# A change to a kernel

A Trainium2 kernel in Tile for eight cores. Each change is traced through the code before it is run; then its result is given, and at the end why.

## The inputs

From the reference program:

~~~python
D_MODEL = 1024
BATCH = 1
SEQ = 256
DEPTH = 1
HEAD_DIM = 64
N_HEADS_NA = 8
N_HEADS_DIL = 8
D_NA = N_HEADS_NA * HEAD_DIM
D_DIL = N_HEADS_DIL * HEAD_DIM
D_MIX = D_NA + D_DIL
GRID_W = 64
NA_ROWS_MAX = 8
NA_COLS = 16
DIL_CONFIGS = ((128, 1), (512, 4), (2048, 16))
Q_BLOCK = 128
PEER_HEADS = 8
PEER_NKEYS = 128
PEER_N = PEER_NKEYS * PEER_NKEYS
PEER_DKEY = 256
PEER_TOPK = 16
PEER_TOKEN_BLOCK = 128
EPS = 1e-6
kernel_name = "hybrid_na_dilated_peer_block"
_drawn_inputs = setup_float32
def setup_float32(seed: int = 0) -> dict:
    key = jax.random.key(0)
    ks = jax.random.split(key, 16)
    f32 = jnp.float32
    L, D = DEPTH, D_MODEL
    def nrm(k, shape, std):
        return jax.random.normal(k, shape, f32) * std
    return {
        "x": nrm(ks[0], (BATCH, SEQ, D), 1.0),
        "c": nrm(ks[1], (BATCH, D), 1.0),
        "ada_w": nrm(ks[2], (L, D, 6 * D), 0.5 * D ** -0.5),
        "ada_b": nrm(ks[3], (L, 6 * D), 0.01),
        "norm1_g": 1.0 + nrm(ks[4], (L, D), 0.02),
        "w_in": nrm(ks[5], (L, D, 3 * D_MIX), D ** -0.5),
        "na_rpb": nrm(ks[6], (L, N_HEADS_NA, 2 * NA_ROWS_MAX - 1, 2 * NA_COLS - 1), 0.1),
        "out_norm_na_g": 1.0 + nrm(ks[7], (L, D_NA), 0.02),
        "out_norm_dil_g": 1.0 + nrm(ks[8], (L, D_DIL), 0.02),
        "w_out": nrm(ks[9], (L, D_MIX, D), D_MIX ** -0.5),
        "norm2_g": 1.0 + nrm(ks[10], (L, D), 0.02),
        "peer_wq": nrm(ks[11], (L, D, PEER_HEADS * PEER_DKEY), D ** -0.5),
        "peer_subkeys": nrm(ks[12], (L, 2, PEER_NKEYS, PEER_DKEY // 2), (PEER_DKEY // 2) ** -0.5),
        "peer_u": nrm(ks[13], (L, PEER_N, D), D ** -0.5),
        "peer_v": nrm(ks[14], (L, PEER_N, D), 1.0),
        "final_g": 1.0 + nrm(ks[15], (D,), 0.02),
    }
def setup_float32(seed=0):
    import zlib
    import numpy as np
    out = dict(_drawn_inputs(seed))
    spreads = {}
    factors = {'norm1_g': 4.169,
     'na_rpb': 2.865,
     'out_norm_na_g': 69.623,
     'out_norm_dil_g': 71.765,
     'final_g': 23.04,
     'norm2_g': 17.964}
    for name, (base, spread) in spreads.items():
        noise = np.random.default_rng([zlib.crc32(name.encode()), seed]).standard_normal(out[name].shape)
        drawn = base * np.exp(spread * noise) if base else spread * noise
        out[name] = __import__('jax').numpy.asarray(drawn.astype(out[name].dtype))
    for name, factor in factors.items():
        out[name] = (out[name] * factor).astype(out[name].dtype)
    return out
def setup_inputs():
    return {k: jnp.asarray(v).astype(jnp.bfloat16) for k, v in setup_float32(0).items()}
~~~

## The kernel

This version passes the check below. Parts that the changes do not touch are left out, as marked.

~~~python
from contextlib import ExitStack
import numpy as np
import ml_dtypes
import concourse.bass as bass
import concourse.tile as tile
from concourse import mybir
F32 = mybir.dt.float32
F16 = mybir.dt.float16
BF16 = mybir.dt.bfloat16
I32 = mybir.dt.int32
U16 = mybir.dt.uint16
AF = mybir.ActivationFunctionType
OP = mybir.AluOpType
AX = mybir.AxisListType
GROUPS = [list(range(8))]
NEG = -1.0e30
EPS = 1e-6
DIL_SCALE = 64.0
def input_shard_spec():
    eight = ("core_a", "core_b", "hbm")
    return {
        "c": (None, eight),
        "ada_w": (None, eight, None),
        "na_rpb": (None, eight, None, None),
        "peer_wq": (None, None, eight),
        "out_norm_na_g": (None, eight),
        "out_norm_dil_g": (None, eight),
    }
def _bias_table():
# ... lines 30 to 32 left out
    mult = (dist <= 64) * 1.0 + (dist % 4 == 0) + (dist % 16 == 0)
# ... lines 34 to 40 left out
    ok = (kc[None, :] >= c0[:, None]) & (kc[None, :] < c0[:, None] + 16)
    na = np.broadcast_to(np.where(ok, 0.0, NEG).astype(bf).view(np.uint16), (8, 128, 64))
    me = np.broadcast_to(np.eye(8).astype(bf).view(np.uint16)[:, None, :], (8, 128, 8))
    return np.ascontiguousarray(np.concatenate([dil, na, me], axis=2)).reshape(1024, 584)
def kernel(tc, ins, outs):
    nc = tc.nc
# ... lines 47 to 50 left out
    ET = mybir.EngineType
    def after(inst, dep, why="bulk load behind an exchange"):
        tc.add_manual_dep(inst.ins, dep.ins.name,
                          mybir.DependencyInfo(mybir.DependencyClass.Sync, mybir.DependencyReason.DATA), reason=why)
        return inst
    with ExitStack() as st:
        cst = st.enter_context(tc.sbuf_pool(name="cst", bufs=1))
        big = st.enter_context(tc.sbuf_pool(name="big", bufs=1))
        wk = st.enter_context(tc.sbuf_pool(name="wk", bufs=1))
        rot = st.enter_context(tc.sbuf_pool(name="rot", bufs=2))
        upl = st.enter_context(tc.sbuf_pool(name="upl", bufs=5))
        pst = st.enter_context(tc.psum_pool(name="pst", bufs=2))
        psm = st.enter_context(tc.psum_pool(name="psm", bufs=2))
        psg = st.enter_context(tc.psum_pool(name="psg", bufs=2))
        st.enter_context(tc.manual_schedule(engines={ET.PE, ET.Activation, ET.DVE, ET.SP}))
        def exchange(dst, src, **pat):
            with tc.collective(replica_groups=GROUPS, shared_outs=[dst], sems=1) as cc:
                (recv,) = cc.sems
                inc = cc.remote_dma_broadcast_einops(dst, src, remote_sem=recv, **pat)
                cc.wait_inc(recv, inc, acquire=[dst])
        def exchanges(items):
            with tc.collective(replica_groups=GROUPS, shared_outs=[i[0] for i in items], sems=len(items)) as cc:
                incs = [cc.remote_dma_broadcast_einops(d, x, remote_sem=sem, **pat)
                        for (d, x, pat), sem in zip(items, cc.sems)]
                for (d, x, pat), sem, inc in zip(items, cc.sems, incs):
                    cc.wait_inc(sem, inc, acquire=[d])
        s.preload_act_table_set("natural_log_exp_and_others")
        ct = cst.tile([128, 1], BF16, name="ct")
        sy.dma_start(out=ct[:], in_=ins["c"].rearrange("o p -> p o"))
        adaw = big.tile([128, 6144], BF16, name="adaw", tag="adaw")
        adsrc = ins["ada_w"][0]
        sy.dma_start(out=adaw[:, 0:2048], in_=adsrc[:, 0:2048])
        xa = big.tile([128, 2, 1024], BF16, name="xa", tag="r1")
        for b in range(2):
            sy.dma_start(out=xa[:, b, :], in_=ins["x"][0][128 * b:128 * b + 128, :])
        vrow = cst.tile([56, 128], BF16, name="vrow")
        sy.dma_start(out=vrow[0:48, :], in_=ins["ada_b"].rearrange("o (k p) -> (o k) p", p=128))
        sy.dma_start(out=vrow[48:56, :], in_=ins["norm1_g"].rearrange("o (k p) -> (o k) p", p=128))
        win = big.tile([128, 8, 6, 64], BF16, name="win", tag="r3")
        wsrc = ins["w_in"].rearrange("o (k p) (c n) -> p (o k) c n", p=128, n=512)
        def load_win(a):
            return [sy.dma_start(out=win[:, :, 2 * a + b, :], in_=wsrc[:, :, 3 * b + a, bass.ds(pid * 64, 64)])
                    for b in range(2)]
        win_q = load_win(0)
        xc = cst.tile([128, 2, 128], BF16, name="xc")
        dif = cst.tile([128, 128], I32, name="dif")
        g.iota(dif[:], pattern=[[1, 128]], base=0, channel_multiplier=-1)
        sumi = cst.tile([128, 128], I32, name="sumi")
        g.iota(sumi[:], pattern=[[1, 128]], base=0, channel_multiplier=1)
        zero = cst.tile([128, 256], BF16, name="zero")
        v.memset(zero[:], 0.0)
        def warm(n, pool=psg, tag="g"):
            wp = pool.tile([128, 256], F32, name="wp", tag=tag)
            for _ in range(n):
                pe.matmul(wp[:], lhsT=zero[:, 0:128], rhs=zero[:], start=True, stop=True)
        warm(6)
        identb = cst.tile([128, 128], BF16, name="identb")
        v.tensor_scalar(out=identb[:], in0=dif[:], scalar1=0, scalar2=None, op0=OP.is_equal)
        ident16 = cst.tile([128, 128], F16, name="ident16")
        v.tensor_copy(out=ident16[:], in_=identb[:])
        ones = cst.tile([128, 128], BF16, name="ones")
        v.memset(ones[:], 1.0 / 1024)
        epst = cst.tile([128, 1], F32, name="epst")
        v.memset(epst[:], EPS)
        ident64 = cst.tile([128, 128], F16, name="ident64")
        v.tensor_scalar(out=ident64[:], in0=ident16[:], scalar1=DIL_SCALE, scalar2=None, op0=OP.mult)
        vrowB = cst.tile([16, 128], BF16, name="vrowB")
        g.dma_start(out=vrowB[0:8, :], in_=ins["norm2_g"].rearrange("o (k p) -> (o k) p", p=128))
        g.dma_start(out=vrowB[8:16, :], in_=ins["final_g"].rearrange("(k p) -> k p", p=128))
        og = cst.tile([128, 1], BF16, name="og")
        g.dma_start(out=og[0:64, :], in_=ins["out_norm_na_g"].rearrange("o p -> p o"))
        g.dma_start(out=og[64:128, :], in_=ins["out_norm_dil_g"].rearrange("o p -> p o"))
        par = cst.tile([16, 128], I32, name="par")
        g.iota(par[:], pattern=[[0, 128]], base=0, channel_multiplier=1)
        iota7 = cst.tile([128, 128], I32, name="iota7")
        g.iota(iota7[:], pattern=[[1, 128]], base=0, channel_multiplier=0)
        code = cst.tile([128, 78], I32, name="code")
# ... lines 128 to 130 left out
        iotaA = cst.tile([128, 16, 16], F16, name="iotaA")
        g.iota(iotaA[:], pattern=[[1, 16], [0, 16]], base=0, channel_multiplier=0,
               allow_small_or_imprecise_dtypes=True)
        sg = cst.tile([128, 1], F32, name="sg")
        v.tensor_scalar(out=sg[:], in0=ct[:], scalar1=-1.0, scalar2=80.0, op0=OP.mult, op1=OP.min)
        s.activation(out=sg[:], in_=sg[:], func=AF.Exp)
        v.tensor_scalar(out=sg[:], in0=sg[:], scalar1=1.0, scalar2=None, op0=OP.add)
        v.reciprocal(out=sg[:], in_=sg[:])
        sc16 = cst.tile([128, 1], F16, name="sc16")
        v.tensor_tensor(out=sc16[:], in0=sg[:], in1=ct[:], op=OP.mult)
        def rpow(dst, ss):
            t = rot.tile(list(ss.shape), F32, name="lnt")
            s.activation(out=t[:], in_=ss, func=AF.Ln, bias=epst[0:ss.shape[0], :])
            s.activation(out=dst, in_=t[:], func=AF.Exp, scale=-0.5)
        def over_t(ap, n=8):
            return ap.unsqueeze(2).broadcast_to([128, n, 32])
        def over_k(ap, n=8):
            return ap.unsqueeze(1).broadcast_to([128, n, 32])
        warm(6, pst, "t")
        ssx = cst.tile([128, 2, 2], F32, name="ssx")
        ss1 = cst.tile([128, 2], F32, name="ss1")
        r0 = cst.tile([128, 2], F32, name="r0")
        diag = wk.tile([128, 2, 128], F16, name="diag")
        def modulate(lo, n, act=False):
            ps = psm.tile([128, n], F32, name="mps", tag="m")
            for f in range(n):
                fc = 128 * (lo + f)
                pe.matmul(ps[:, f:f + 1], lhsT=adaw[:, fc:fc + 128], rhs=sc16[:], start=True, stop=True)
            mine = wk.tile([128, n], F32, name="mymod%d" % lo)
            got = s.activation(out=mine[:], in_=ps[:], func=AF.Copy) if act else v.tensor_copy(out=mine[:], in_=ps[:])
            parts = wk.tile([128, 8, n], F32, name="mod8_%d" % lo)
            return got, parts, (parts[:], mine[:], dict(repeat="R p f -> S p R f"))
        def mod_sum(dst, parts, lo, n):
            v.tensor_reduce(out=dst, in_=parts[:].rearrange("p r f -> p f r"), axis=AX.X, op=OP.add)
            return v.tensor_tensor(out=dst, in0=dst, in1=vec[:, lo:lo + n], op=OP.add)
        got_my, parts1, m_exchange = modulate(0, 16)
        exchanges([m_exchange])
        junk = big.tile([128, 2, 1024], BF16, name="junk", tag="wout")
        for b in range(2):
            s.activation(out=junk[:, b, 0:512], in_=xa[:, b, 0:512], func=AF.Square, accum_out=ssx[:, b, 0:1])
            v.scalar_tensor_tensor(out=junk[:, b, 512:1024], in0=xa[:, b, 512:1024], scalar=1.0, in1=xa[:, b, 512:1024],
                                   op0=OP.mult, op1=OP.mult, accum_out=ssx[:, b, 1:2])
        vec = cst.tile([128, 72], F32, name="vec")
        vps = pst.tile([128, 56], BF16, name="vps", tag="t")
        warm(6, psm, "m")
        pe.transpose(vps[:], vrow[:], identb[0:56, 0:56])
        warm(5, psm, "m")
        v.tensor_tensor(out=ss1[:], in0=ssx[:, :, 0], in1=ssx[:, :, 1], op=OP.add)
        s.activation(out=ss1[:], in_=ss1[:], func=AF.Ln, bias=epst[:], scale=1.0 / 1024)
        s.activation(out=r0[:], in_=ss1[:], func=AF.Exp, scale=-0.5)
        modA = cst.tile([128, 16], F32, name="modA")
        v.tensor_copy(out=vec[:, 0:56], in_=vps[:])
        for b in range(2):
            v.tensor_scalar(out=diag[:, b, :], in0=identb[:], scalar1=r0[:, b:b + 1], scalar2=None, op0=OP.mult)
        mod_sum(modA[:], parts1, 0, 16)
        A1 = cst.tile([128, 8], F32, name="A1")
        v.scalar_tensor_tensor(out=A1[:], in0=modA[:, 8:16], scalar=1.0, in1=vec[:, 48:56], op0=OP.add, op1=OP.mult)
        xTp = [(psm if j % 2 == 0 else psg).tile([128, 2, 256], F32, name="xTp%d" % j, tag="s" if j % 2 == 0 else "g")
               for j in range(4)]
        CK = (0, 2, 1, 3, 4, 6, 5, 7)
        for k in CK:
            for b in range(2):
                pe.matmul(xTp[k // 2][:, k % 2, 128 * b:128 * b + 128], lhsT=xa[:, b, 128 * k:128 * k + 128],
                          rhs=diag[:, b, :], start=True, stop=True)
        rpb = cst.tile([128, 6, 64], BF16, name="rpb")
        rh = ins["na_rpb"].rearrange("a b c d -> (a b c d)")
# ... lines 197 to 201 left out
        bias = big.tile([128, 584], U16, name="bias", tag="bias")
# ... lines 203 to 205 left out
        namask = bias[:, 512:576].bitcast(BF16)
        myhot = bias[:, 576:584].bitcast(BF16)
        sy.dma_start(out=adaw[:, 2048:5120], in_=adsrc[:, 2048:5120])
        sy.dma_start(out=xc[:], in_=ins["x"][0][:, bass.ds(pid * 128, 128)].rearrange("(b p) d -> p b d", p=128))
        wcol = cst.tile([128, 8, 128], BF16, name="wcol")
        wo = ins["w_out"].rearrange("o (h k p) n -> h p (o k) n", h=2, p=64)
        for h in range(2):
            sy.dma_start(out=wcol[64 * h:64 * h + 64, :, :], in_=wo[h][:, :, bass.ds(pid * 128, 128)])
        hT = big.tile([128, 8, 256], F16, name="hT", tag="r2")
        for k in CK:
            i = xTp[k // 2][:, k % 2, :]
            if (k // 2) % 2 == 0:
                hT_inst = v.tensor_scalar(out=hT[:, k, :], in0=i, scalar1=A1[:, k:k + 1], scalar2=modA[:, k:k + 1],
                                          op0=OP.mult, op1=OP.add)
            else:
                s.activation(out=hT[:, k, :], in_=i, func=AF.Identity, scale=A1[:, k:k + 1], bias=modA[:, k:k + 1])
        v.tensor_scalar(out=sumi[:], in0=sumi[:], scalar1=127, scalar2=None, op0=OP.bitwise_and)
        flip = cst.tile([128, 128], BF16, name="flip")
        v.tensor_scalar(out=flip[:], in0=sumi[:], scalar1=63, scalar2=None, op0=OP.is_equal)
        blk = cst.tile([128, 2], BF16, name="blk")
        v.memset(blk[:, 0:2], 0.0)
        v.memset(blk[0:64, 0:1], 1.0 / 512)
        v.memset(blk[64:128, 1:2], 1.0 / 512)
        iotaT = cst.tile([128, 128, 16], F16, name="iotaT")
        iota_inst = g.iota(iotaT[:], pattern=[[1, 128], [0, 16]], base=0, channel_multiplier=0,
               allow_small_or_imprecise_dtypes=True)
        tc.add_manual_dep(iota_inst.ins, hT_inst.ins.name,
                          mybir.DependencyInfo(mybir.DependencyClass.NoSync, mybir.DependencyReason.DATA),
                          reason="not ahead of the exchanges")
        sps = [[(psm if h == 0 else psg).tile([128, 256], F32, name="sp%d%d" % (h, b), tag="s" if h == 0 else "g")
                for b in range(2)] for h in range(2)]
        pps = [psm.tile([128, 256], F32, name="pp%d" % j, tag="m") for j in range(2)]
        qk = [wk.tile([128, 256], F16, name="qk%d" % j) for j in range(2)]
        vv = wk.tile([128, 2, 128], F16, name="vv")
        oT = wk.tile([128, 256], F16, name="oT")
        def project(j):
            for k in CK:
                pe.matmul(pps[j][:], lhsT=win[:, k, 2 * j:2 * j + 2, :].rearrange("p a b -> p (a b)"), rhs=hT[:, k, :],
                          start=(k == CK[0]), stop=(k == CK[7]))
            if j == 0:
                s.activation(out=qk[0][:], in_=pps[0][:], func=AF.Copy, scale=0.125)
            else:
                v.tensor_copy(out=qk[1][:], in_=pps[1][:])
        v_evac = [pst.tile([128, 128], F32, name="ppv", tag="t") for _ in range(2)]
        def project_v(b):
            for k in range(8):
                pe.matmul(v_evac[b][:], lhsT=hT[:, k, 128 * b:128 * b + 128],
                          rhs=win[:, k, 4:6, :].rearrange("p a b -> p (a b)"), start=(k == 0), stop=(k == 7))
        rpbm = cst.tile([128, 6, 64], BF16, name="rpbm")
        v.tensor_tensor(out=rpbm[:], in0=rpb[:], in1=namask.unsqueeze(1).broadcast_to([128, 6, 64]), op=OP.add)
        project(0)
        project(1)
        for b in range(2):
            pe.matmul(sps[1][b][:], lhsT=ident64[:], rhs=dilb[:, b, :], start=True, stop=False)
        for b in range(2):
            pe.matmul(sps[0][b][:], lhsT=flip[:], rhs=rpbm[:, 2 - 2 * b:6 - 2 * b, :].rearrange("p a b -> p (a b)"),
                      start=True, stop=False)
        for h in (1, 0):
            for b in range(2):
                pe.matmul(sps[h][b][:], lhsT=qk[0][64 * h:64 * h + 64, 128 * b:128 * b + 128],
                          rhs=qk[1][64 * h:64 * h + 64, :], start=False, stop=True)
        for b in range(2):
            project_v(b)
        ps_, sms = {}, {}
        for h in (1, 0):
            for b in range(2):
                mx = wk.tile([128, 1], F32, name="mx%d%d" % (h, b))
                v.tensor_reduce(out=mx[:], in_=sps[h][b][:], axis=AX.X, op=OP.max, negate=True)
                p = wk.tile([128, 256], F16, name="p%d%d" % (h, b))
                sm = wk.tile([128, 1], F32, name="sm%d%d" % (h, b))
                s.activation(out=p[:], in_=sps[h][b][:], func=AF.Exp, bias=mx[:], accum_out=sm[:])
                ps_[h, b], sms[h, b] = p, sm
        ptps = {}
        def recip(h, b):
            v.reciprocal(out=sms[h, b][:], in_=sms[h, b][:])
        def scale_p(h, b):
            p = ps_[h, b]
            v.tensor_scalar(out=p[:], in0=p[:], scalar1=sms[h, b][:], scalar2=None, op0=OP.mult)
        recip(1, 0)
        recip(1, 1)
# ... lines 286 to 293 left out
        for h in (1, 0):
            ptps[h] = pst.tile([128, 2, 256], F16, name="ptp", tag="t")
# ... lines 296 to 298 left out
        pTs = [wk.tile([128, 2, 256], F16, name="pT%d" % h) for h in range(2)]
        s.activation(out=pTs[1][:], in_=ptps[1][:], func=AF.Copy)
        v.tensor_copy(out=pTs[0][:], in_=ptps[0][:])
        ops = psm.tile([128, 256], F32, name="ops", tag="s")
        _, parts2, m2_exchange = modulate(16, 24, True)
        vpsB = psm.tile([128, 16], BF16, name="vpsB", tag="m")
        pe.transpose(vpsB[:], vrowB[:], identb[0:16, 0:16])
        for h in (1, 0):
            for kb in range(2):
                pe.matmul(ops[64 * h:64 * h + 64, :], lhsT=vv[:, kb, 64 * h:64 * h + 64], rhs=pTs[h][:, kb, :],
                          start=(kb == 0), stop=(kb == 1))
        warm(3)
        ogf = cst.tile([128, 1], F32, name="ogf")
        v.tensor_copy(out=ogf[:], in_=og[:])
        v.tensor_scalar(out=oT[:], in0=ops[:], scalar1=ogf[:], scalar2=None, op0=OP.mult)
        sqo = wk.tile([128, 256], BF16, name="sqo")
        s.activation(out=sqo[:], in_=ops[:], func=AF.Square)
        ssp = psm.tile([2, 256], F32, name="ssp", tag="m")
        pe.matmul(ssp[:], lhsT=blk[:], rhs=sqo[:], start=True, stop=True)
        ssb = wk.tile([2, 256], BF16, name="ssb")
        v.tensor_copy(out=ssb[:], in_=ssp[:])
        oall = big.tile([128, 8, 256], F16, name="oall", tag="r0")
        ss16 = wk.tile([16, 256], BF16, name="ss16")
        exchanges([m2_exchange, (oall[:], oT[:], dict(repeat="R p f -> S p R f")),
                   (ss16[:], ssb[:], dict(repeat="R p f -> S (R p) f"))])
        wq = big.tile([128, 8, 256], BF16, name="wq", tag="wq")
        sy.dma_start(out=wq[:], in_=ins["peer_wq"].rearrange("o (k p) n -> p (o k) n", p=128))
        subk = cst.tile([128, 2, 128], BF16, name="subk")
        sy.dma_start(out=subk[:], in_=ins["peer_subkeys"].rearrange("o q n d -> n (o q) d"))
        Uq = [upl.tile([128, 4, 1024], BF16, name="uq") for _ in range(4)]
        us = ins["peer_u"].rearrange("o (a b) d -> a (o b) d", a=128)
        vs = ins["peer_v"].rearrange("o (a b) d -> a (o b) d", a=128)
        bulk = []
        def load_rows(dst, src, il, dep=None):
            d = sy.dma_start(out=dst[:, il % 4, :], in_=src[:, bass.ds(pid * 16 + il, 1), :])
            if dep is not None:
                after(d, dep)
            if len(bulk) >= 3:
                after(d, bulk[-3], "paced bulk load")
            bulk.append(d)
        for il in range(4):
            load_rows(Uq[il // 4], us, il)
        v.tensor_copy(out=vec[:, 56:72], in_=vpsB[:])
        xcp = pst.tile([128, 2, 128], BF16, name="xcp", tag="t")
        for b in range(2):
            pe.transpose(xcp[:, b, :], xc[:, b, :], identb[:])
        xcT = wk.tile([128, 256], BF16, name="xcT")
        v.tensor_copy(out=xcT[:], in_=xcp[:].rearrange("p b t -> p (b t)"))
        sel = cst.tile([16, 2, 128], BF16, name="sel")
        v.tensor_scalar(out=par[:], in0=par[:], scalar1=1, scalar2=None, op0=OP.bitwise_and)
        for h in range(2):
            v.tensor_scalar(out=sel[:, h, :], in0=par[:], scalar1=h, scalar2=None, op0=OP.is_equal)
        one8 = cst.tile([8, 128], BF16, name="one8")
        got_o = v.memset(one8[:], 1.0)
        for il in range(4, 9):
            load_rows(Uq[il // 4], us, il, got_o if il == 4 else None)
        modB = cst.tile([128, 24], F32, name="modB")
        mod_sum(modB[:], parts2, 16, 24)
        G1, SH2, SC2 = modB[:, 0:8], modB[:, 8:16], modB[:, 16:24]
        mine2 = wk.tile([128, 2, 8], F32, name="mine2")
        A2 = mine2[:, 1, :]
        v.scalar_tensor_tensor(out=A2, in0=SC2, scalar=1.0, in1=vec[:, 56:64], op0=OP.add, op1=OP.mult)
        v.tensor_copy(out=mine2[:, 0, :], in_=G1)
        v.tensor_tensor(out=mine2[:], in0=mine2[:], in1=myhot.unsqueeze(1).broadcast_to([128, 2, 8]), op=OP.mult)
        own2 = cst.tile([128, 2], F32, name="own2")
        v.tensor_reduce(out=own2[:], in_=mine2[:], axis=AX.X, op=OP.add)
        h2n = wk.tile([128, 8, 264], F16, name="h2n")
        v.tensor_copy(out=h2n[:, :, 256], in_=SH2)
        UT = big.tile([128, 16, 8, 128], BF16, name="UT")
        gl = big.tile([128, 16, 256], F16, name="gl")
        done_t = [0]
        Vq = []
        def load_v(i):
            t = upl.tile([128, 4, 1024], BF16, name="uq")
            for il in range(4 * i, 4 * i + 4):
                load_rows(t, vs, il)
            Vq.append(t)
        wide = [True]
        uts = []
        def u_transposes_pe(il):
            done_t[0] = il + 1
            for hf in range(2):
                pool, tag = (psg, "g") if wide[0] and il % 2 else (pst, "t")
                ut = pool.tile([128, 4, 128], BF16, name="ut", tag=tag)
                for c in range(4):
                    cc_ = 4 * hf + c
                    pe.transpose(ut[:, c, :], Uq[il // 4][:, il % 4, 128 * cc_:128 * cc_ + 128], identb[:])
                uts.append((il, hf, ut))
        def u_evac(ev):
            for e in ev:
                il, hf, ut = uts.pop(0)
                if e == "v":
                    v.tensor_copy(out=UT[:, il, 4 * hf:4 * hf + 4, :], in_=ut[:])
                else:
                    s.activation(out=UT[:, il, 4 * hf:4 * hf + 4, :], in_=ut[:], func=AF.Copy)
                if hf and il % 4 == 3 and il // 4 < 3:
                    late_v.append(il // 4 + 1)
        def u_transposes(ev, upto):
            while done_t[0] < upto:
                u_transposes_pe(done_t[0])
                u_evac(ev)
        late_v = []
        u_transposes("ss", 1)
        warm(2, psm, "s")
        yps = [psm.tile([128, 256], F32, name="yps%d" % h, tag="s") for h in range(2)]
        rps = [psm.tile([128, 256], F32, name="rps%d" % h, tag="m") for h in range(2)]
        for h in range(2):
            pe.matmul(rps[h][:], lhsT=sel[:, h, :], rhs=ss16[:], start=True, stop=True)
        for k in range(8):
            for h in range(2):
                sl = slice(64 * h, 64 * h + 64)
                pe.matmul(yps[h][:], lhsT=wcol[sl, k, :], rhs=oall[sl, k, :], start=(k == 0), stop=(k == 7))
        r1 = wk.tile([128, 2, 256], F32, name="r1", tag="w2a")
        for h in range(2):
            rpow(r1[:, h, :], rps[h][:])
        x2 = wk.tile([128, 256], F32, name="x2")
        for h in range(2):
            v.scalar_tensor_tensor(out=r1[:, h, :], in0=yps[h][:], scalar=own2[:, 0:1], in1=r1[:, h, :],
                                   op0=OP.mult, op1=OP.mult)
            v.tensor_tensor(out=x2[:], in0=r1[:, h, :], in1=xcT[:] if h == 0 else x2[:], op=OP.add)
        h2o = wk.tile([128, 256], F16, name="h2o")
        sq2 = wk.tile([128, 256], BF16, name="sq2")
        v.tensor_tensor(out=sq2[:], in0=x2[:], in1=x2[:], op=OP.mult)
        u_transposes("ss", 3)
        s.activation(out=h2o[:], in_=x2[:], func=AF.Copy, scale=own2[:, 1:2])
        u_transposes_pe(3)
        ss2p = psm.tile([1, 256], F32, name="ss2p", tag="m")
        pe.matmul(ss2p[:], lhsT=ones[:, 0:1], rhs=sq2[:], start=True, stop=True)
        ss2b = wk.tile([1, 256], BF16, name="ss2b")
        got_h = v.tensor_copy(out=ss2b[:], in_=ss2p[:])
        h2T = big.tile([128, 8, 256], F16, name="h2T", tag="r1")
        u_evac("sv")
        ss8 = wk.tile([8, 256], BF16, name="ss8")
        xnew = wk.tile([128, 8, 32], F32, name="xnew")
        exchanges([(h2T[:], h2o[:], dict(repeat="R p f -> S p R f")),
                   (ss8[:], ss2b[:], dict(repeat="R p f -> S (R p) f")),
                   (xnew[:], x2[:], dict(rearrange="R p (S t) -> S p R t"))])
        for il in range(9, 16):
            load_rows(Uq[il // 4], us, il, got_h if il == 9 else None)
        sy.dma_start(out=adaw[:, 5120:6144], in_=adsrc[:, 5120:6144])
        def a_block(il):
            ap_ = psm.tile([128, 257], F32, name="ap", tag="m")
            for c in range(8):
                pe.matmul(ap_[:], lhsT=UT[:, il, c, :], rhs=h2n[:, c, 0:257], start=(c == 0), stop=(c == 7))
            ub = rot.tile([128, 1], F32, name="ub")
            s.activation(out=ub[:], in_=ap_[:, 256:257], func=AF.Copy)
            s.activation(out=gl[:, il, :], in_=ap_[:, 0:256], func=AF.Gelu, bias=ub[:])
        load_v(0)
        skT = cst.tile([128, 2, 128], BF16, name="skT")
        skp = pst.tile([128, 2, 128], BF16, name="skp", tag="t")
        for q in range(2):
            pe.transpose(skp[:, q, :], subk[:, q, :], identb[:])
        v.tensor_copy(out=skT[:], in_=skp[:])
        qbp = psg.tile([128, 2], F32, name="qbp", tag="g")
        for q in range(2):
            for c in range(8):
                pe.matmul(qbp[:, q:q + 1], lhsT=wq[:, c, 128 * q:128 * q + 128], rhs=h2n[:, c, 256:257],
                          start=(c == 0), stop=(c == 7))
        qb = cst.tile([128, 2], F32, name="qb")
        v.tensor_copy(out=qb[:], in_=qbp[:])
        u_transposes("sv", 6)
        r2 = wk.tile([128, 256], F16, name="r2")
        r2p = psm.tile([128, 256], F32, name="r2p", tag="m")
        pe.matmul(r2p[:], lhsT=one8[:], rhs=ss8[:], start=True, stop=True)
        rpow(r2[:], r2p[:])
        s.preload_act_table_set("gelu_and_others")
        qT = wk.tile([128, 2, 256], F16, name="qT")
        qf = wk.tile([128, 2, 256], F32, name="qf", tag="w2b")
        for q in range(2):
            pp = psm.tile([128, 256], F32, name="pq", tag="s")
            for c in range(8):
                pe.matmul(pp[:], lhsT=wq[:, c, 128 * q:128 * q + 128], rhs=h2T[:, c, :], start=(c == 0), stop=(c == 7))
            o = qT[:, q, :].rearrange("p (h r t) -> p r h t", h=2, r=8)
            v.tensor_tensor(out=qf[:, q, :], in0=pp[:], in1=r2[:], op=OP.mult)
            v.tensor_scalar(out=o, in0=qf[:, q, :].rearrange("p (r h t) -> p r h t", h=2, t=16), scalar1=qb[:, q:q + 1],
                            scalar2=None, op0=OP.add)
        g.tensor_tensor(out=h2n[:, 5:8, 0:256], in0=h2T[:, 5:8, :], in1=r2[:].unsqueeze(1).broadcast_to([128, 3, 256]),
                        op=OP.mult)
        v.tensor_tensor(out=h2n[:, 0:5, 0:256], in0=h2T[:, 0:5, :], in1=r2[:].unsqueeze(1).broadcast_to([128, 5, 256]),
                        op=OP.mult)
        u_transposes("ss", 8)
        wide[0] = False
        scp = psm.tile([128, 2, 2, 128], F32, name="scp", tag="s")
        for q in range(2):
            for b in range(2):
                pe.matmul(scp[:, q, b, :], lhsT=qT[:, q, 128 * b:128 * b + 128], rhs=skT[:, q, :], start=True, stop=True)
        ge = wk.tile([128, 2, 16], F32, name="ge")
        def route():
            scs = wk.tile([128, 4, 128], I32, name="scs", tag="w2c")
            v.scalar_tensor_tensor(out=scs[:], in0=scp[:].rearrange("p q b n -> p (q b) n").bitcast(I32), scalar=-128,
                                   in1=iota7[:].unsqueeze(1).broadcast_to([128, 4, 128]),
                                   op0=OP.bitwise_and, op1=OP.bitwise_or)
            top = wk.tile([128, 2, 2, 16], F32, name="top")
            topf = top[:].rearrange("p q b a -> p (q b) a")
            x0 = scs[:].bitcast(F32)
            x1 = wk.tile([128, 4, 128], F32, name="x1", tag="w2a")
# ... lines 495 to 500 left out
            tix = wk.tile([128, 4, 16], I32, name="tix")
            v.tensor_scalar(out=tix[:], in0=topf.bitcast(I32), scalar1=127, scalar2=None, op0=OP.bitwise_and)
            tixb = wk.tile([128, 4, 16, 16], F16, name="tixb", tag="w2d")
            g.tensor_copy(out=tixb[:], in_=tix[:].unsqueeze(3).broadcast_to([128, 4, 16, 16]))
            cand = wk.tile([128, 2, 78], F32, name="cand")
            for (o, a0, na, nb) in ((0, 0, 2, 16), (32, 2, 2, 5), (42, 4, 12, 3)):
                v.tensor_tensor(out=cand[:, :, o:o + na * nb].rearrange("p b (x y) -> p b x y", y=nb),
                                in0=top[:, 0, :, a0:a0 + na].unsqueeze(3).broadcast_to([128, 2, na, nb]),
                                in1=top[:, 1, :, 0:nb].unsqueeze(2).broadcast_to([128, 2, na, nb]), op=OP.add)
            ci = cand[:].bitcast(I32)
            v.scalar_tensor_tensor(out=ci, in0=ci, scalar=-256, in1=code[:].unsqueeze(1).broadcast_to([128, 2, 78]),
                                   op0=OP.bitwise_and, op1=OP.bitwise_or)
            best = wk.tile([128, 2, 16], F32, name="best")
            c1 = wk.tile([128, 2, 78], F32, name="c1")
# ... lines 515 to 518 left out
            for b in range(2):
                v.max(out=best[:, b, 8:16], in_=c1[:, b])
            v.tensor_tensor(out=ge[:], in0=best[:], in1=best[:, :, 0:1].broadcast_to([128, 2, 16]), op=OP.subtract)
            pa = wk.tile([128, 2, 2, 16], I32, name="pa")
            bi = best[:].bitcast(I32)
            v.tensor_scalar(out=pa[:, 0], in0=bi, scalar1=4, scalar2=15, op0=OP.logical_shift_right,
                            op1=OP.bitwise_and)
            v.tensor_scalar(out=pa[:, 1], in0=bi, scalar1=15, scalar2=None, op0=OP.bitwise_and)
            paf = wk.tile([128, 4, 16], F16, name="paf")
            v.tensor_copy(out=paf[:], in_=pa[:].rearrange("p q b j -> p (q b) j"))
            gd = wk.tile([128, 2, 16], F32, name="gd")
            return paf, gd, tixb
        def route2(paf, gd, tixb):
            v.tensor_scalar(out=gd[:], in0=ge[:], scalar1=-1.0, scalar2=1.0, op0=OP.mult, op1=OP.add)
            eq = wk.tile([128, 4, 16, 16], F16, name="eq", tag="w2b")
# ... lines 534 to 539 left out
            gz = wk.tile([128, 2], F32, name="gz")
# ... lines 541 to 544 left out
            pk = wk.tile([128, 2, 3, 16], F16, name="pk")
# ... lines 546 to 550 left out
        def send_route(pk):
            pkp = pst.tile([48, 256], F16, name="pkp", tag="t")
            for b in range(2):
                pe.transpose(pkp[:, 128 * b:128 * b + 128], pk[:, b].rearrange("p a b -> p (a b)"), ident16[:])
            pks = wk.tile([48, 8, 2, 16], F16, name="pks")
            v.tensor_copy(out=pks[:], in_=pkp[:].rearrange("p (b s t) -> p s b t", b=2, s=8))
            rt = wk.tile([128, 3, 32], F16, name="rt")
            exchange(rt[:], pks[:].rearrange("p s b t -> p (s b t)"),
                     rearrange="R (k j) (S t) -> S (R j) k t", sizes=dict(k=3))
            return rt
        ohs = big.tile([128, 2, 2, 128, 16], F16, name="ohs", tag="wout")
        eh = wk.tile([128, 8, 32], F16, name="eh")
        el = wk.tile([128, 16, 32], F16, name="el")
        def one_hots(b, rt):
            v.tensor_tensor(out=ohs[:, b, 0], in0=rt[:, 0, 16 * b:16 * b + 16].unsqueeze(1).broadcast_to([128, 128, 16]),
                            in1=iotaT[:], op=OP.is_equal)
            if b == 0:
                loi = wk.tile([128, 32], I32, name="loi")
                v.tensor_copy(out=loi[:], in_=rt[:, 1, :])
                v.tensor_scalar(out=loi[:], in0=loi[:], scalar1=15, scalar2=None, op0=OP.bitwise_and)
                lo = wk.tile([128, 32], F16, name="lo")
                v.tensor_copy(out=lo[:], in_=loi[:])
                hi = wk.tile([128, 32], F16, name="hi")
# ... lines 574 to 585 left out
        gss = [big.tile([128, 128, 16], F16, name="gs%d" % b, tag="r%d" % b) for b in range(2)]
        def gate_matrix(b, tqs, ev):
            gs = gss[b]
            for tq in tqs:
                gp = psg.tile([128, 4, 128], F32, name="gp", tag="g")
# ... lines 591 to 600 left out
            gr = big.tile([128, 8, 16, 16], F16, name="gr%d" % b, tag="r%d" % (2 + b))
# ... lines 602 to 604 left out
        W = big.tile([128, 16, 256], F16, name="W")
        Wv = W[:].rearrange("p i (r h t) -> p i r h t", h=2, t=16)
        glv = gl[:].rearrange("p i (r h t) -> p i r h t", h=2, t=16)
        def weigh(iq, b, gr):
            sl = slice(4 * iq, 4 * iq + 4)
            v.tensor_tensor(out=Wv[:, sl, :, b, :], in0=gr[:, :, sl, :].rearrange("p r i t -> p i r t"),
                            in1=glv[:, sl, :, b, :], op=OP.mult)
        def flush_v():
            while late_v:
                load_v(late_v.pop(0))
        flush_v()
        parts_r = route()
        for il in range(4):
# ... lines 618 to 638 left out
        _, parts3, m3_exchange = modulate(40, 8, True)
# ... lines 640 to 650 left out
        G2 = cst.tile([128, 8], F32, name="G2")
# ... lines 652 to 659 left out
        class Half:
            def __init__(self, hf, pool, tag):
                self.hf = hf
                self.sqs = {}
                self.xf = wk.tile([128, 8, 16], F32, name="xf%d" % hf)
                self.xg = wk.tile([128, 8, 16], BF16, name="xg%d" % hf)
                self.cs = psg.tile([16, 1], F32, name="cs4_%d" % hf, tag="g")
                self.fp = [pool.tile([16, 512], BF16, name="fp%d%d" % (hf, j), tag=tag) for j in range(2)]
            def multiply(self, c0, c1):
                n = c1 - c0
                ypart = wk.tile([128, 8, n, 16], BF16, name="ypart%d_%d" % (self.hf, c0))
                for c in range(c0, c1):
                    yp = psm.tile([128, 128], F32, name="yp", tag="m")
# ... lines 673 to 681 left out
                yall = wk.tile([128, 8, 16 * n], BF16, name="yall%d_%d" % (self.hf, c0))
                exchange(yall[:], ypart[:].rearrange("p s c t -> p (s c t)"), rearrange="R p (S f) -> S p R f")
                return yall
            def finish(self, c0, c1, yall):
                n, sl, xf = c1 - c0, slice(c0, c1), self.xf
                ysum = psm.tile([128, 16 * n], F32, name="ysum", tag="m")
                for r in range(8):
                    pe.matmul(ysum[:], lhsT=identb[:], rhs=yall[:, r, :], start=(r == 0), stop=(r == 7))
                v.tensor_tensor(out=xf[:, sl], in0=ysum[:].rearrange("p (c t) -> p c t", t=16),
                                in1=xnv[:, self.hf, sl], op=OP.add)
                sq = wk.tile([128, n, 16], BF16, name="sqf%d_%d" % (self.hf, c0))
                s.activation(out=sq[:], in_=xf[:, sl], func=AF.Square)
                self.sqs[c0] = sq
                gf = vec[:, 64 + c0:64 + c1].unsqueeze(2).broadcast_to([128, n, 16])
                v.tensor_tensor(out=self.xg[:, sl], in0=xf[:, sl], in1=gf, op=OP.mult)
            def finish_pe(self, c0, c1):
                sq = self.sqs[c0]
                for c in range(c0, c1):
                    pe.matmul(self.cs[:], lhsT=sq[:, c - c0, :], rhs=ones[:, 0:1], start=(c == 0), stop=(c == 7))
                for c in range(c0, c1):
                    pe.transpose(self.fp[c // 4][:, 128 * (c % 4):128 * (c % 4) + 128], self.xg[:, c, :], identb[:])
            def store(self):
                r3 = wk.tile([16, 1], F32, name="r3_%d" % self.hf)
                rpow(r3[:], self.cs[:])
                fo = wk.tile([16, 1024], BF16, name="fo%d" % self.hf, tag=("w2c", "w2d")[self.hf])
                v.tensor_scalar(out=fo[:, 0:512], in0=self.fp[0][:], scalar1=r3[:], scalar2=None, op0=OP.mult)
                s.activation(out=fo[:, 512:1024], in_=self.fp[1][:], func=AF.Copy, scale=r3[:])
                fall = big.tile([16, 8, 1024], BF16, name="fall%d" % self.hf, tag=("adaw", "wout")[self.hf])
                exchange(fall[:], fo[:], repeat="R p f -> S p R f")
                sy.dma_start(out=out[0].rearrange("(r h p) d -> h p r d", r=8, h=2)[self.hf], in_=fall[:])
# ... lines 712 to 733 left out
~~~

## The check

Each version is built for the chip and then run in the instruction-level simulator with its race detector on. The run must end, and the outputs must be finite and agree with the reference within bounds. A version can fail by a data race, a semaphore race, a deadlock, NaN or inf, wrong values, a read of memory that it has not written, or a refusal by the build. The simulator fills memory that was never written with NaN and refuses most reads of bytes that still belong to an earlier tile. Tile gives a tile its slot at its first write; tiles of one tag take their slots in the order in which the code first writes them, while other ready work may be reordered; a deadlock over slots is found when the kernel is built. The race detector takes semaphore waits and drains, with what follows from them, as order. Queue order serves between TensorE's matmuls and transposes, except in the row-tile case below; on another engine it does not order a compute instruction's write after an earlier compute instruction's read, whatever the distance. It also counts as data races, when nothing orders them, two engines on one PSUM bank and 32-partition quadrant, reads included; two matmuls from different row tiles of one tiling mode into one bank and quadrant; and two Pool instructions in which different Q7 cores both read or both write the same 16 partitions, the cores being counted from each operand's start partition. A wait on an engine's compute instruction covers its earlier compute instructions. Most reads of SBUF or PSUM bytes last written under another tensor's name are refused, padding included.

## Change 1, to the kernel above

~~~diff
--- before.py
+++ after.py
@@ -142,6 +142,19 @@
             t = rot.tile(list(ss.shape), F32, name="lnt")
             s.activation(out=t[:], in_=ss, func=AF.Ln, bias=epst[0:ss.shape[0], :])
             s.activation(out=dst, in_=t[:], func=AF.Exp, scale=-0.5)
+        sel = cst.tile([16, 2, 128], BF16, name="sel")
+        v.tensor_scalar(out=par[:], in0=par[:], scalar1=1, scalar2=None, op0=OP.bitwise_and)
+        one8 = cst.tile([8, 128], BF16, name="one8")
+        v.memset(one8[:], 1.0)
+        for h in range(2):
+            v.tensor_scalar(out=sel[:, h, :], in0=par[:], scalar1=h, scalar2=None, op0=OP.is_equal)
+        v.tensor_scalar(out=sumi[:], in0=sumi[:], scalar1=127, scalar2=None, op0=OP.bitwise_and)
+        flip = cst.tile([128, 128], BF16, name="flip")
+        v.tensor_scalar(out=flip[:], in0=sumi[:], scalar1=63, scalar2=None, op0=OP.is_equal)
+        blk = cst.tile([128, 2], BF16, name="blk")
+        v.memset(blk[:, 0:2], 0.0)
+        v.memset(blk[0:64, 0:1], 1.0 / 512)
+        v.memset(blk[64:128, 1:2], 1.0 / 512)
         def over_t(ap, n=8):
             return ap.unsqueeze(2).broadcast_to([128, n, 32])
         def over_k(ap, n=8):
@@ -160,6 +173,12 @@
             got = s.activation(out=mine[:], in_=ps[:], func=AF.Copy) if act else v.tensor_copy(out=mine[:], in_=ps[:])
             parts = wk.tile([128, 8, n], F32, name="mod8_%d" % lo)
             return got, parts, (parts[:], mine[:], dict(repeat="R p f -> S p R f"))
+        def modulate_pe(lo, n):
+            ps = psm.tile([128, n], F32, name="mps", tag="m")
+            for f in range(n):
+                fc = 128 * (lo + f)
+                pe.matmul(ps[:, f:f + 1], lhsT=adaw[:, fc:fc + 128], rhs=sc16[:], start=True, stop=True)
+            return ps
         def mod_sum(dst, parts, lo, n):
             v.tensor_reduce(out=dst, in_=parts[:].rearrange("p r f -> p f r"), axis=AX.X, op=OP.add)
             return v.tensor_tensor(out=dst, in0=dst, in1=vec[:, lo:lo + n], op=OP.add)
@@ -180,11 +199,11 @@
         s.activation(out=r0[:], in_=ss1[:], func=AF.Exp, scale=-0.5)
         modA = cst.tile([128, 16], F32, name="modA")
         v.tensor_copy(out=vec[:, 0:56], in_=vps[:])
-        for b in range(2):
-            v.tensor_scalar(out=diag[:, b, :], in0=identb[:], scalar1=r0[:, b:b + 1], scalar2=None, op0=OP.mult)
         mod_sum(modA[:], parts1, 0, 16)
         A1 = cst.tile([128, 8], F32, name="A1")
         v.scalar_tensor_tensor(out=A1[:], in0=modA[:, 8:16], scalar=1.0, in1=vec[:, 48:56], op0=OP.add, op1=OP.mult)
+        for b in range(2):
+            v.tensor_scalar(out=diag[:, b, :], in0=identb[:], scalar1=r0[:, b:b + 1], scalar2=None, op0=OP.mult)
         xTp = [(psm if j % 2 == 0 else psg).tile([128, 2, 256], F32, name="xTp%d" % j, tag="s" if j % 2 == 0 else "g")
                for j in range(4)]
         CK = (0, 2, 1, 3, 4, 6, 5, 7)
@@ -219,13 +238,6 @@
                                           op0=OP.mult, op1=OP.add)
             else:
                 s.activation(out=hT[:, k, :], in_=i, func=AF.Identity, scale=A1[:, k:k + 1], bias=modA[:, k:k + 1])
-        v.tensor_scalar(out=sumi[:], in0=sumi[:], scalar1=127, scalar2=None, op0=OP.bitwise_and)
-        flip = cst.tile([128, 128], BF16, name="flip")
-        v.tensor_scalar(out=flip[:], in0=sumi[:], scalar1=63, scalar2=None, op0=OP.is_equal)
-        blk = cst.tile([128, 2], BF16, name="blk")
-        v.memset(blk[:, 0:2], 0.0)
-        v.memset(blk[0:64, 0:1], 1.0 / 512)
-        v.memset(blk[64:128, 1:2], 1.0 / 512)
         iotaT = cst.tile([128, 128, 16], F16, name="iotaT")
         iota_inst = g.iota(iotaT[:], pattern=[[1, 128], [0, 16]], base=0, channel_multiplier=0,
                allow_small_or_imprecise_dtypes=True)
@@ -266,6 +278,11 @@
                           rhs=qk[1][64 * h:64 * h + 64, :], start=False, stop=True)
         for b in range(2):
             project_v(b)
+        mod2 = modulate_pe(16, 24)
+        vx = psm.tile([128, 272], BF16, name="vx", tag="m")
+        pe.transpose(vx[:, 0:16], vrowB[:], identb[0:16, 0:16])
+        for b in range(2):
+            pe.transpose(vx[:, 16 + 128 * b:144 + 128 * b], xc[:, b, :], identb[:])
         ps_, sms = {}, {}
         for h in (1, 0):
             for b in range(2):
@@ -275,6 +292,13 @@
                 sm = wk.tile([128, 1], F32, name="sm%d%d" % (h, b))
                 s.activation(out=p[:], in_=sps[h][b][:], func=AF.Exp, bias=mx[:], accum_out=sm[:])
                 ps_[h, b], sms[h, b] = p, sm
+        mine_b = wk.tile([128, 24], F32, name="mymod16")
+        s.activation(out=mine_b[:], in_=mod2[:], func=AF.Copy)
+        parts2 = wk.tile([128, 8, 24], F32, name="mod8_16")
+        exchanges([(parts2[:], mine_b[:], dict(repeat="R p f -> S p R f"))])
+        s.activation(out=vec[:, 56:72], in_=vx[:, 0:16], func=AF.Copy)
+        xcT = wk.tile([128, 256], BF16, name="xcT")
+        s.activation(out=xcT[:], in_=vx[:, 16:272], func=AF.Copy)
         ptps = {}
         def recip(h, b):
             v.reciprocal(out=sms[h, b][:], in_=sms[h, b][:])
@@ -300,14 +324,10 @@
         s.activation(out=pTs[1][:], in_=ptps[1][:], func=AF.Copy)
         v.tensor_copy(out=pTs[0][:], in_=ptps[0][:])
         ops = psm.tile([128, 256], F32, name="ops", tag="s")
-        _, parts2, m2_exchange = modulate(16, 24, True)
-        vpsB = psm.tile([128, 16], BF16, name="vpsB", tag="m")
-        pe.transpose(vpsB[:], vrowB[:], identb[0:16, 0:16])
         for h in (1, 0):
             for kb in range(2):
                 pe.matmul(ops[64 * h:64 * h + 64, :], lhsT=vv[:, kb, 64 * h:64 * h + 64], rhs=pTs[h][:, kb, :],
                           start=(kb == 0), stop=(kb == 1))
-        warm(3)
         ogf = cst.tile([128, 1], F32, name="ogf")
         v.tensor_copy(out=ogf[:], in_=og[:])
         v.tensor_scalar(out=oT[:], in0=ops[:], scalar1=ogf[:], scalar2=None, op0=OP.mult)
@@ -316,10 +336,22 @@
         ssp = psm.tile([2, 256], F32, name="ssp", tag="m")
         pe.matmul(ssp[:], lhsT=blk[:], rhs=sqo[:], start=True, stop=True)
         ssb = wk.tile([2, 256], BF16, name="ssb")
-        v.tensor_copy(out=ssb[:], in_=ssp[:])
+        got_o = v.tensor_copy(out=ssb[:], in_=ssp[:])
+        modB = cst.tile([128, 24], F32, name="modB")
+        mod_sum(modB[:], parts2, 16, 24)
+        G1, SH2, SC2 = modB[:, 0:8], modB[:, 8:16], modB[:, 16:24]
+        mine2 = wk.tile([128, 2, 8], F32, name="mine2")
+        A2 = mine2[:, 1, :]
+        v.scalar_tensor_tensor(out=A2, in0=SC2, scalar=1.0, in1=vec[:, 56:64], op0=OP.add, op1=OP.mult)
+        v.tensor_copy(out=mine2[:, 0, :], in_=G1)
+        v.tensor_tensor(out=mine2[:], in0=mine2[:], in1=myhot.unsqueeze(1).broadcast_to([128, 2, 8]), op=OP.mult)
+        own2 = cst.tile([128, 2], F32, name="own2")
+        v.tensor_reduce(out=own2[:], in_=mine2[:], axis=AX.X, op=OP.add)
+        h2n = wk.tile([128, 8, 264], F16, name="h2n")
+        v.tensor_copy(out=h2n[:, :, 256], in_=SH2)
         oall = big.tile([128, 8, 256], F16, name="oall", tag="r0")
         ss16 = wk.tile([16, 256], BF16, name="ss16")
-        exchanges([m2_exchange, (oall[:], oT[:], dict(repeat="R p f -> S p R f")),
+        exchanges([(oall[:], oT[:], dict(repeat="R p f -> S p R f")),
                    (ss16[:], ssb[:], dict(repeat="R p f -> S (R p) f"))])
         wq = big.tile([128, 8, 256], BF16, name="wq", tag="wq")
         sy.dma_start(out=wq[:], in_=ins["peer_wq"].rearrange("o (k p) n -> p (o k) n", p=128))
@@ -336,34 +368,8 @@
             if len(bulk) >= 3:
                 after(d, bulk[-3], "paced bulk load")
             bulk.append(d)
-        for il in range(4):
-            load_rows(Uq[il // 4], us, il)
-        v.tensor_copy(out=vec[:, 56:72], in_=vpsB[:])
-        xcp = pst.tile([128, 2, 128], BF16, name="xcp", tag="t")
-        for b in range(2):
-            pe.transpose(xcp[:, b, :], xc[:, b, :], identb[:])
-        xcT = wk.tile([128, 256], BF16, name="xcT")
-        v.tensor_copy(out=xcT[:], in_=xcp[:].rearrange("p b t -> p (b t)"))
-        sel = cst.tile([16, 2, 128], BF16, name="sel")
-        v.tensor_scalar(out=par[:], in0=par[:], scalar1=1, scalar2=None, op0=OP.bitwise_and)
-        for h in range(2):
-            v.tensor_scalar(out=sel[:, h, :], in0=par[:], scalar1=h, scalar2=None, op0=OP.is_equal)
-        one8 = cst.tile([8, 128], BF16, name="one8")
-        got_o = v.memset(one8[:], 1.0)
-        for il in range(4, 9):
-            load_rows(Uq[il // 4], us, il, got_o if il == 4 else None)
-        modB = cst.tile([128, 24], F32, name="modB")
-        mod_sum(modB[:], parts2, 16, 24)
-        G1, SH2, SC2 = modB[:, 0:8], modB[:, 8:16], modB[:, 16:24]
-        mine2 = wk.tile([128, 2, 8], F32, name="mine2")
-        A2 = mine2[:, 1, :]
-        v.scalar_tensor_tensor(out=A2, in0=SC2, scalar=1.0, in1=vec[:, 56:64], op0=OP.add, op1=OP.mult)
-        v.tensor_copy(out=mine2[:, 0, :], in_=G1)
-        v.tensor_tensor(out=mine2[:], in0=mine2[:], in1=myhot.unsqueeze(1).broadcast_to([128, 2, 8]), op=OP.mult)
-        own2 = cst.tile([128, 2], F32, name="own2")
-        v.tensor_reduce(out=own2[:], in_=mine2[:], axis=AX.X, op=OP.add)
-        h2n = wk.tile([128, 8, 264], F16, name="h2n")
-        v.tensor_copy(out=h2n[:, :, 256], in_=SH2)
+        for il in range(9):
+            load_rows(Uq[il // 4], us, il, got_o if il == 2 else None)
         UT = big.tile([128, 16, 8, 128], BF16, name="UT")
         gl = big.tile([128, 16, 256], F16, name="gl")
         done_t = [0]
@@ -399,7 +405,8 @@
                 u_evac(ev)
         late_v = []
         u_transposes("ss", 1)
-        warm(2, psm, "s")
+        u_transposes_pe(1)
+        warm(3, psm, "s")
         yps = [psm.tile([128, 256], F32, name="yps%d" % h, tag="s") for h in range(2)]
         rps = [psm.tile([128, 256], F32, name="rps%d" % h, tag="m") for h in range(2)]
         for h in range(2):
@@ -419,8 +426,10 @@
         h2o = wk.tile([128, 256], F16, name="h2o")
         sq2 = wk.tile([128, 256], BF16, name="sq2")
         v.tensor_tensor(out=sq2[:], in0=x2[:], in1=x2[:], op=OP.mult)
-        u_transposes("ss", 3)
+        u_evac("ss")
+        u_transposes_pe(2)
         s.activation(out=h2o[:], in_=x2[:], func=AF.Copy, scale=own2[:, 1:2])
+        u_evac("ss")
         u_transposes_pe(3)
         ss2p = psm.tile([1, 256], F32, name="ss2p", tag="m")
         pe.matmul(ss2p[:], lhsT=ones[:, 0:1], rhs=sq2[:], start=True, stop=True)
~~~

### Trace

**Step 1. The hunks.**
- Hunk 1: `sel`, `one8`, `flip`, `blk` and the in-place masks of `par` and `sumi` move up behind `rpow`. All are on DVE, in pool `cst`.
- Hunk 2: adds `modulate_pe`, a `psm` tile of tag "m" and its matmuls.
- Hunk 3: both `diag` writes go behind `mod_sum` and `A1`.
- Hunk 4: drops the old `sumi`/`flip`/`blk` lines.
- Hunk 5: PE gets `modulate_pe(16, 24)` and three transposes into `vx` (bf16 [128, 272], "m") after `project_v`.
- Hunk 6: ACT gets `mine_b`, the copy to `vec[:, 56:72]` and `xcT`; `parts2` gets its own exchange.
- Hunk 7: removes `modulate(16, 24, True)`, `vpsB` and `warm(3)` on psg "g".
- Hunk 8: `got_o` becomes the `ssb` copy; the `modB`..`h2n[:, :, 256]` chain moves ahead of the `oall` exchange, which drops from three items to two.
- Hunk 9: nine row loads in one loop, the dependency at il == 2; `xcp` goes.
- Hunks 10 and 11: `u_transposes_pe(1)` goes early, `warm(3, psm, "s")` replaces two matmuls, and the evacuations are split up.

**Step 2. Are the moved constants' inputs written yet?** `par` comes from `g.iota(par[:], ...)`, `sumi` from `g.iota(sumi[:], ...)`; both stand above `sg`, hence above the new place. No printed line between the new and old places reads `sumi` or `par`. Lines 128 to 130 stand above both places, and their content is not guessed. `sel` keeps [16, 2, 128], read by `rps`; `one8` is read by the `r2p` matmul. DVE now waits for two early Pool iotas. No printed Pool line ahead of them needs a DVE result, so no ring forms.

**Step 3. `diag` behind the first exchange.** `mod_sum(modA[:], parts1, 0, 16)` waits for `parts1`, whose source `mine` is copied from `ps` on DVE earlier. Nothing in that exchange reads `diag`. Its reader is the xTp matmul, later in the text; `r0` is written by ACT before it. The order costs time only.

**Step 4. Tag "m" by slot.** With A and B as the two banks: pps0 A, pps1 B, mod2 A, vx B, ssp A, rps0 B, rps1 A, ss2p B, taking printed tiles only (lines 286 to 293 and 296 to 298 are left out).
- mod2 needs pps0 read: `s.activation(out=qk[0][:], ...)` in `project(0)`, already needed by the score matmuls ahead of it on PE.
- vx needs pps1 read: `v.tensor_copy(out=qk[1][:], ...)`, same place.
- ssp needs mod2 read: `mine_b` on ACT, behind four Exps that need only sps and mx.
- rps0 needs vx read: the `vec` and `xcT` copies.

ACT reaches `mine_b` before it needs `ptps` or `ops`, so ACT never waits for a PE instruction that waits for it. The order of first writes has no cycle.

**Step 5. Is `vx` legal in one bank?** 272 × 2 = 544 bytes, under 2048. Outputs are columns 0:16, 16:144 and 144:272, byte starts 0, 32 and 288, all on words, all even counts. The Trainium skill says a 2-byte transpose writes word pairs and clears the bank's bits. Here pairs are aligned and nothing accumulates in that bank, so the values stay. Inputs: `vrowB` [16, 128] with `identb[0:16, 0:16]` gives [128, 16]; `xc[:, b, :]` gives [128, 128].

Row tiles: the first transpose contracts 16 partitions starting at row 0, the others 128. Could that be two row tiles of one mode? The 16-row one is a small tile at row 0 and the others span the full array, thus different modes, and their rows include row 0. No second small tile at another row exists. Queue order serves them.

**Step 6. ACT reading `vx` and writing `vec`.** ACT may read bf16 in PSUM at any element-aligned start; column 16 is byte 32. The outputs are SBUF. `vec[:, 56:72]` is 16 fp32 columns, disjoint from DVE's `vec[:, 0:56]`. `vec[:, 56:64]` is first read by the A2 instruction, after this in text, a cross-engine edge the framework tracks. Columns 64:72 are read by `finish`, far later. Copy needs no table change. The bank holds no PE write after the reads until rps0, which waits for release.

**Step 7. `modulate_pe(16, 24)` operands.** f = 0 reads adaw columns 2048:2176; f = 12 reads 3584:3712; f = 23 reads 4992:5120. The load `adaw[:, 2048:5120]` is issued earlier on SP and covers exactly this. `sc16` is ready. `xc` is loaded behind it on SP, and neither load waits on the PE work. The tile [128, 24] fp32 is 96 bytes. Each column is a single start matmul, and the cleared bits touch no open sum: the open sums during those matmuls are none, as sps and v_evac end with stop=True and lie in other banks.

**Step 8. The separate exchange.** Source `mine_b` [128, 24], destination `parts2` [128, 8, 24], the former shapes. Names mymod16 and mod8_16 are no longer made by `modulate`, so no clash; `modulate(40, 8, True)` makes the 40 names. Could it hang across cores? Each core's send needs its own `mine_b`, which depends on the first exchange and local loads only. `parts2` has its own slot, with no earlier reader. The `oall` exchange follows in the same order on every core. DVE blocks at `mod_sum(modB...)` after having issued oT and ssb, so nothing that a peer needs for `parts2` lies behind that wait. The two-item call passes two semaphores by `len(items)`, matching.

**Step 9. The moved chain.** `myhot` is a slice of bias, read already through `namask`'s tile. `G1`, `SH2` and `SC2` come from modB, all 24 columns written by the reduce. `own2` and `h2n[:, :, 256]` precede their readers. `h2n` has no shared tag, so an earlier first write displaces no one.

**Step 10. Loads.** il 0 and 1 are free; il 2 waits for `got_o`, the ssb copy, whose ancestors are scores, ops and ssp. None reads Uq or anything behind il 2 on SP; wq and subk are issued before. il 3 to 8 are paced on bulk[-3]. Rows 0 to 8 go to Uq[0], Uq[1] and Uq[2][0], as before; il 9 still follows `got_h`.

**Step 11. The transposes queue.** `u_transposes("ss", 1)`: il 0 in two "t" banks, evacuated. `u_transposes_pe(1)`: il odd, so two "g" banks; earlier printed owners sps[1][*] were read by max and Exp. uts holds (1,0), (1,1). `warm(3, psm, "s")`: wp, then yps0 and yps1, with yps1 on wp's bank, or vice versa; ops is released by oT and sqo.

Next `u_evac("ss")` pops il 1. `u_transposes_pe(2)` takes "t", free since il 0's evacuation. h2o, then `u_evac("ss")` pops il 2. `u_transposes_pe(3)` takes "g", freed by il 1's evacuation. `u_evac("sv")` pops il 3 and appends 1 to late_v. done_t = 4, so `u_transposes("sv", 6)` goes on with 4 and 5. No pop meets an empty list, and every UT block is filled as before.

ACT order is evac 0, rpow ×4, evac 1, h2o, evac 2, evac 3's first half. h2o waits on x2 from DVE, x2 on yps, and the yps matmuls precede `u_transposes_pe(2)` on PE. This closes.

**Step 12. Removed things.** `vpsB`, `xcp` and `m2_exchange` have no printed reader left. `warm(3)` only wrote a scratch tile. SBUF does not grow.

**Step 13. Weighing.** No step led to a fault. The riskiest new access is the shared `vx` bank with its two ACT reads while PE goes on. It is closed by `ssp` sitting in the other slot and rps0 having to wait for the `xcT` copy. What remains open is the left-out evacuation lines and the builder's placing of the earlier exchange. The forecast is a pass.

Verdict before the run: it passes the check (chance of passing: 88 in 100).

### Result

The version passed the check.

## Why change 1 passed

A near version deadlocked:

~~~text
concourse.bass_interp.DeadlockException: Deadlock detected!
Tile ssp_455 (needed by I-456, InstMatmult from kernel.py::329) is waiting for a slot of tag 'm' of pool 'psm' (bufs=2); all of that tag's slots are held by vpsB_440, xcp_442.
If the tiles on a line above must be live at the same time, raise bufs= for their tag or give some of them another tag.
Core 0, ins I-458, InstTensorCopy from kernel.py::331 deadlocked waiting for instruction I-456, InstMatmult from kernel.py::329 to complete in instruction I-458
Core 0, ins I-459, InstTensorCopy from kernel.py::332 deadlocked waiting for instruction I-458, InstTensorCopy from kernel.py::331 to start in instruction I-459
[cut]
~~~

From that version to this one (the hunks that bear on the fault; 2 others are left out):

~~~diff
--- before.py
+++ after.py
@@ -274,4 +280,8 @@
             project_v(b)
         mod2 = modulate_pe(16, 24)
+        vx = psm.tile([128, 272], BF16, name="vx", tag="m")
+        pe.transpose(vx[:, 0:16], vrowB[:], identb[0:16, 0:16])
+        for b in range(2):
+            pe.transpose(vx[:, 16 + 128 * b:144 + 128 * b], xc[:, b, :], identb[:])
         ps_, sms = {}, {}
         for h in (1, 0):
@@ -287,4 +297,7 @@
         parts2 = wk.tile([128, 8, 24], F32, name="mod8_16")
         exchanges([(parts2[:], mine_b[:], dict(repeat="R p f -> S p R f"))])
+        s.activation(out=vec[:, 56:72], in_=vx[:, 0:16], func=AF.Copy)
+        xcT = wk.tile([128, 256], BF16, name="xcT")
+        s.activation(out=xcT[:], in_=vx[:, 16:272], func=AF.Copy)
         ptps = {}
         def recip(h, b):
@@ -311,9 +324,4 @@
         s.activation(out=pTs[1][:], in_=ptps[1][:], func=AF.Copy)
         v.tensor_copy(out=pTs[0][:], in_=ptps[0][:])
-        vpsB = psm.tile([128, 16], BF16, name="vpsB", tag="m")
-        pe.transpose(vpsB[:], vrowB[:], identb[0:16, 0:16])
-        xcp = psm.tile([128, 2, 128], BF16, name="xcp", tag="m")
-        for b in range(2):
-            pe.transpose(xcp[:, b, :], xc[:, b, :], identb[:])
         ops = psm.tile([128, 256], F32, name="ops", tag="s")
         for h in (1, 0):
@@ -330,13 +338,4 @@
         ssb = wk.tile([2, 256], BF16, name="ssb")
         got_o = v.tensor_copy(out=ssb[:], in_=ssp[:])
-        v.tensor_copy(out=vec[:, 56:72], in_=vpsB[:])
-        xcT = wk.tile([128, 256], BF16, name="xcT")
-        v.tensor_copy(out=xcT[:], in_=xcp[:].rearrange("p b t -> p (b t)"))
-        sel = cst.tile([16, 2, 128], BF16, name="sel")
-        v.tensor_scalar(out=par[:], in0=par[:], scalar1=1, scalar2=None, op0=OP.bitwise_and)
-        for h in range(2):
-            v.tensor_scalar(out=sel[:, h, :], in0=par[:], scalar1=h, scalar2=None, op0=OP.is_equal)
-        one8 = cst.tile([8, 128], BF16, name="one8")
-        v.memset(one8[:], 1.0)
         modB = cst.tile([128, 24], F32, name="modB")
         mod_sum(modB[:], parts2, 16, 24)
~~~

The riskiest place is tag "m" of `psm`, which has two slots. `mod2` and `vx` fill both, and the next printed tile of that tag is `ssp`. It takes `mod2`'s slot, whose reader is `s.activation(out=mine_b[:], in_=mod2[:], func=AF.Copy)`. That copy stands on ACT ahead of everything that depends on `ssp`. The two ACT reads of `vx` stand there too, so neither slot hangs on DVE work behind `ssb`.

The near version shows what this prevents. Its `vpsB` and `xcp` took both slots, as the message says: "all of that tag's slots are held by vpsB_440, xcp_442". Their readers, the DVE copies to `vec[:, 56:72]` and `xcT`, came after `got_o = v.tensor_copy(out=ssb[:], in_=ssp[:])`. So the `ssp` matmul (I-456) waited for a slot, the `ssb` copy (I-458) waited for I-456, and the `vec` copy that would free `vpsB` (I-459) waited behind I-458.

The deciding rule is that, when all of a tag's slots are held, the next tile gets one only after one of the tiles holding them has had its last use, while DVE keeps the written order here. It comes from the stated check and the message. The build found the cycle, so nothing reached a chip.

The trace in hindsight. The forecast was right. Step 4 decided it: it listed the tag "m" tiles by slot, gave `ssp` the slot of `mod2`, and named `mine_b` and the two `vx` copies on ACT as the releases. Step 13 named the same place.

Step 11 is false in "rpow ×4": the loop `for h in range(2)` calls `rpow` twice, and each call issues two activations, four in all. The order drawn from it stands.

Step 4 (set aside by its own note on left-out lines) and step 11's "earlier printed owners" rest on printed tiles only. The pass settles for this check the doubt over how the builder places the added exchange, and over the row tiles in `vx`'s bank.

To carry over. When a change moves PSUM tiles or their evacuations within a tag of two slots, list the tag's first writes in order and check that each slot's last reader stands, on its own engine's queue, ahead of every instruction that depends on the tile taking that slot.
